# A change to a kernel

A Trainium2 kernel in raw Bass. Each change is traced through the code before it is run; then its result is given, and at the end why.

## The inputs

From the reference program:

~~~python
D_MODEL = 1024
BATCH = 1
SEQ = 256
DEPTH = 2
GRID_W = 64
CTX_LEN = 256
N_HEADS = 8
Q_LORA = 256
KV_LORA = 128
QK_NOPE = 64
QK_ROPE = 32
V_HEAD = 64
ATT_WIDTH = N_HEADS * V_HEAD
ATT_SCALE = (QK_NOPE + QK_ROPE) ** -0.5
ROPE_BASE = 10000.0
Q_BLOCK = 128
FOURIER_WIDTH = 256
POOL_WINDOWS = (2, 4, 8, 16)
POOL_GROUP = 64
POOL_WIDTH = POOL_GROUP * len(POOL_WINDOWS)
N_BRANCH = 3
IN_WIDTH = Q_LORA + KV_LORA + QK_ROPE + FOURIER_WIDTH + POOL_WIDTH + N_BRANCH * D_MODEL
SPLITS = (Q_LORA, Q_LORA + KV_LORA, Q_LORA + KV_LORA + QK_ROPE,
          Q_LORA + KV_LORA + QK_ROPE + FOURIER_WIDTH,
          Q_LORA + KV_LORA + QK_ROPE + FOURIER_WIDTH + POOL_WIDTH)
PEER_HEADS = 8
N_KEYS = 128
N_EXPERTS = N_KEYS * N_KEYS
PEER_QDIM = 256
PEER_TOPK = 16
TOKEN_BLOCK = 128
EPS = 1e-6
DEPTH_2 = 1
HEAD_DIM = 64
ATT_WIDTH_2 = D_MODEL // 2
RWKV_WIDTH = D_MODEL - ATT_WIDTH_2
ATT_HEADS = ATT_WIDTH_2 // HEAD_DIM
RWKV_HEADS = RWKV_WIDTH // HEAD_DIM
AAA_LORA = 64
def setup_inputs(seed=0):
    out = dict(first_inputs(seed))
    for name, value in second_inputs(seed + 1).items():
        if name != "x":
            out[name + "_2"] = value
    return out
def setup_inputs(seed=0):
    import zlib
    import numpy as np
    out = dict(_drawn_inputs(seed))
    spreads = {}
    factors = {'ctx': 3.729,
     'b_mod': 3.685,
     'norm1_g': 5.989,
     'norm2_g': 4.273,
     'b_gate': 8.0,
     'q_norm_g': 8.0,
     'kv_norm_g': 8.0,
     'pool_scale': 7.913,
     'final_g': 2.793,
     'norm1_g_2': 4.937,
     'q_norm_g_2': 8.0,
     'k_norm_g_2': 8.0,
     'w_decay_up_2': 7.856,
     'k_k_2': 5.664,
     'k_a_2': 4.375,
     'lnx_g_2': 8.0,
     'lnx_b_2': 33.274,
     'norm2_g_2': 8.0,
     'peer_w_query_2': 3.573,
     'peer_sub_keys1_2': 3.729,
     'peer_sub_keys2_2': 3.695,
     'peer_u_2': 4.027,
     'peer_v_2': 3.595}
    for name, (base, spread) in spreads.items():
        noise = np.random.default_rng([zlib.crc32(name.encode()), seed]).standard_normal(out[name].shape)
        drawn = base * np.exp(spread * noise) if base else spread * noise
        out[name] = __import__('jax').numpy.asarray(drawn.astype(out[name].dtype))
    for name, factor in factors.items():
        out[name] = (out[name] * factor).astype(out[name].dtype)
    return out
~~~

## The kernel

This version passes the check below. Parts that the changes do not touch are left out, as marked.

~~~python
import math
import numpy as np
import concourse.bass as bass
import concourse.mybir as mybir
from contextlib import ExitStack
F32 = mybir.dt.float32
U32 = mybir.dt.uint32
I32 = mybir.dt.int32
ALU = mybir.AluOpType
ACT = mybir.ActivationFunctionType
AX = mybir.AxisListType.X
M, AD, SU = ALU.mult, ALU.add, ALU.subtract
D = 1024
# ... lines 14 to 18 left out
def const_tables():
# ... lines 20 to 55 left out
    sel = np.zeros((4, 128, 128))
# ... lines 57 to 85 left out
class Mem:
    def __init__(self, arena, *ranges):
        self.arena, self.free = arena, [list(r) for r in ranges]
    def __call__(self, *shape, dt=F32):
        n = int(np.prod(shape))
        for r in self.free:
            if r[1] - r[0] >= n:
                a0 = r[0]
                r[0] += n
                break
        else:
            raise ValueError(f"no room for {shape}: {self.free}")
        a = self.arena[:, a0:a0 + n]
        if dt is not F32:
            a = a.bitcast(dt)
        names = "abcd"[:len(shape)]
        if len(shape) > 1:
            a = a.rearrange(f"p ({' '.join(names)}) -> p {' '.join(names)}", **{c: s for c, s in zip(names[1:], shape[1:])})
        return a
class Walk:
    def __init__(self, e, K):
        self.e, self.K, self.S = e, K, K.S
        self.got, self.put, self.known, self.latest, self.before = {}, {}, {}, None, None
        self.uses = [0] * 8
        self.rings = {k: Ring(v) for k, v in RINGS.items()}
# ... lines 111 to 114 left out
        self.rows, self.units = 0, 0
        self.base, self.shared = 0, 0
        self.halves_in = 0
    def wait_ge(self, sem, value):
        if value > self.known.get(sem.name, 0):
            self.e.wait_ge(sem, value)
            self.known[sem.name] = value
# ... lines 122 to 124 left out
    def inc(self, sem, n=1):
        self.put[sem.name] = self.put.get(sem.name, 0) + n
        self.before, self.latest = self.latest, (sem, self.put[sem.name])
        return sem, n
# ... lines 129 to 135 left out
        self.K.marks[name] = self.latest
    def bank(self, ring=None):
        ring = ring or self.ring
        i = ring.ids[ring.turn % len(ring.ids)]
        ring.turn += 1
        self.uses[i] += 1
        return Bank(i, self.uses[i], self.K.psum[:, 512 * i:512 * i + 512])
    def vacant(self, b):
        return self.S.free[b.i], b.n - 1
    def full(self, b):
        return self.S.full[b.i], b.n
    def drained(self, b):
        return self.S.free[b.i], b.n
    def fill(self, b):
        self.before, self.latest = self.latest, (self.S.full[b.i], b.n)
        return self.S.full[b.i], 1
    def drain(self, b):
        self.before, self.latest = self.latest, (self.S.free[b.i], b.n)
        return self.S.free[b.i], 1
# ... lines 155 to 164 left out
    def weave(self, front, back, rate, rings=("front", "back"), slots=(None, None), done=()):
        ring, slot = self.ring, self.slot
        done, owed, hold, steps, left = set(done), 0.0, 0, 0, True
        def unit():
            self.cost = 1.0
            self.ring = self.rings[rings[1]]
            self.slot = self.slots[slots[1]] if slots[1] else slot
            return next(back, "end")
        need = None
        while True:
            self.ring = self.rings[rings[0]]
            self.slot = self.slots[slots[0]] if slots[0] else slot
            need = next(front, "end")
            if need == "end":
                break
            steps += 1
            owed = min(owed + (rate(steps) if callable(rate) else rate), 8.0)
            while left and ((need and need not in done) or (owed >= 1.0 and steps >= hold)):
                said = unit()
                owed -= self.cost
                self.units += 1
                if said == "end":
                    left = False
                elif said:
                    if said[0] == "after":
                        hold = said[1]
                    else:
                        done.update(said[1:])
            assert not need or need in done or not left, need
        while left:
            left = unit() != "end"
            self.units += 1
        self.ring, self.slot = ring, slot
# ... lines 198 to 202 left out
        for _ in stage:
# ... lines 204 to 222 left out
    def units_of(self, n):
        for _ in range(n):
            yield
# ... lines 226 to 310 left out
    def second_norm(self, t):
        yield from self.units_of(4)
    def z_block(self, t, j):
        yield from self.units_of(2)
    def shift(self, j):
        yield
    def second_rows(self):
        pass
    def attend2(self):
# ... lines 320 to 331 stand in the diff
        pass
    def main(self):
        K, A, NB = self.K, self.K.A, self.K.NB
        GR, BG, BCR, GR2 = K.GR, K.BG, K.BCR, K.GR2
        area = lambda *ranges: Mem(K.arena, *ranges)
# ... lines 337 to 339 left out
        def temps(mem):
            return dict(qt=mem(768), kt=mem(768), kvt=mem(1024), junk=mem(256), rt=mem(3, 128), CQ=mem(2, 128), CK=mem(128))
        def peer_top(mem):
            m = dict(SV=mem(16, 16), SI=mem(16, 16, dt=U32), SF=mem(16, 16), tmp=mem(4, 128), CA=mem(8, 256),
# ... lines 344 to 469 left out
        self.weave(x_second(), self.modhalf(K.H2R, vectors), 0.65, rings=("five", "few"), slots=("two", "third"))
# ... lines 471 to 493 left out
        self.weave(self.gather([0, 1], tables, gelu, [(1, 0, 5), (1, 0, 5)]), queries_then_second(queries), RATE1, done=done)
        self.folded(6)
        self.fence()
        self.slot, self.ring = self.slots["three"], self.rings["wide"]
        self.run(self.second_norm(1))
        for n, j in enumerate(blocks):
# ... lines 500 to 505 left out
        self.second_there()
        def recur_and_first():
            yield from self.recur()
# ... lines 509 to 521 stand in the diff
        self.fence()
        self.ring = self.rings["wide"]
        self.run(self.project(2, 0, K.HT2, area((BG, NB))(512)))
# ... lines 525 to 529 left out
        self.slot, self.ring = self.slots["two"], self.rings["back"]
# ... lines 531 to 540 left out
def heads(a, n=64):
    return a.rearrange("p (h n) -> p h n", n=n)
def eight(a):
    return a.unsqueeze(2).to_broadcast([128, 8, 64])
# ... lines 545 to 548 left out
def groups(a):
    return a.rearrange("p (g h v) -> p g h v", g=2, h=4)
def pairs(a):
    return a.rearrange("p g h v -> p (g h v)")
def part(w, d, c, g):
    return w[64 * d:64 * d + 64, c, 4 * g:4 * g + 4, :].rearrange("p h s -> p (h s)")
def v4(a):
    return a.rearrange("p (h c s) -> p h c s", h=4, c=4)
def at4(w, t, hf):
    return w[:, 4 * t:4 * t + 4, 4 * hf:4 * hf + 4, :].rearrange("p c h s -> p h c s")
def chunks_of(bt, d):
    return [2 * bt, 2 * bt + 1] if d == 0 else [7 - 2 * bt, 6 - 2 * bt]
class Vector(Walk):
    def tt(self, o, a, b, op, inc=None, free=False):
        if not free:
            self.follow(inc)
        self.e.tensor_tensor(o, a, b, op).then_inc(*(inc or self.inc(self.S.vec)))
    def ts(self, o, a, s1, s2, op0, op1, inc=None, free=False):
        if not free:
            self.follow(inc)
        if s2 is None:
# ... lines 570 to 572 left out
    def stt(self, o, a, s, b, op0, op1, inc=None, free=False, accum=None):
# ... lines 574 to 576 left out
    def copy(self, o, a, inc=None):
        self.follow(inc)
        self.e.tensor_copy(o, a).then_inc(*(inc or self.inc(self.S.vec)))
    def red(self, o, a, op, inc=None):
        self.follow(inc)
        self.e.tensor_reduce(o, a, AX, op).then_inc(*(inc or self.inc(self.S.vec)))
    def recip(self, o, a, inc=None):
        self.follow(inc)
        self.e.reciprocal(o, a).then_inc(*(inc or self.inc(self.S.vec)))
    def memset(self, o, v, inc=None):
# ... lines 587 to 592 left out
        K, S = self.K, self.S
# ... lines 594 to 596 left out
        self.tt(K.svb, K.svb, K.cv, M, inc=self.inc(S.silu))
# ... lines 598 to 601 left out
        K, S = self.K, self.S
# ... lines 603 to 608 left out
    def modcols(self, at, cols, j):
        b = self.bank()
        self.wait_ge(*self.full(b))
        self.copy(cols[:, 8 * j:8 * j + 8], b.ap[:, 0:8], inc=self.drain(b))
        yield
    def affine(self, cols, who, HT):
        K = self.K
# ... lines 616 to 621 left out
    def modvec(self, l, at, js):
        K, S = self.K, self.S
        m = 2 if l < 2 else 1
        for j in js:
# ... lines 626 to 629 left out
            self.wait_ge(*self.full(b))
# ... lines 631 to 635 left out
            self.tt(md, b.ap[0:m, :], bias, AD, inc=self.drain(b))
            self.mark(("bias", l, j))
            yield
    def modhalf(self, at, vectors):
        K, S = self.K, self.S
        m = 2 if vectors[0][0] < 2 else 1
        md = K.arena[0:m, at + 1024:at + 1536]
        def finish(n, b):
            self.wait_ge(*self.full(b))
# ... lines 645 to 648 left out
            self.tt(md, b.ap[0:m, :], K.arena[0:m, at + 512 * (n % 2):at + 512 * (n % 2) + 512], AD, inc=self.drain(b))
# ... lines 650 to 665 left out
        S = self.S
# ... lines 667 to 671 left out
        K, S = self.K, self.S
# ... lines 673 to 688 left out
    def tok_major(self, l, c0, n, dst, HTs):
        self.load()
        for i in range(2 * len(HTs)):
            b = self.bank()
            if i % 2 == 0:
                self.wait_ge(*self.full(b))
                self.copy(dst(i), b.ap[:, 0:n], inc=self.drain(b))
# ... lines 696 to 699 left out
        K = self.K
# ... lines 701 to 709 left out
        self.tt(x2, r[2], r[0], AD, inc=turned and self.inc(turned))
    def latents(self, l, m, t, z, QT, KT, VV):
        K, S = self.K, self.S
# ... lines 713 to 727 left out
    def turns(self, l, m, t, z, QT, KT, VV):
        S, n = self.S, t % 2
# ... lines 730 to 736 left out
        if KT is not None:
            kr = z[:, 384:416]
# ... lines 739 to 748 left out
    def attend(self, nk, bufs, QT, kvs, AT):
        K, S = self.K, self.S
# ... lines 751 to 753 left out
        for s in range(19):
# ... lines 755 to 764 left out
            if 2 <= s < 18:
                bt = self.bank(second)
# ... lines 767 to 783 left out
        K = self.K
# ... lines 785 to 852 left out
        S = self.S
# ... lines 854 to 860 left out
    def top16(self, v, ix, src, tmp, b=None):
        e, S, n = self.e, self.S, len(v)
        self.wait_ge(*self.own())
        step = [None] * n
# ... lines 865 to 889 left out
        K, S = self.K, self.S
# ... lines 891 to 932 left out
        K, S = self.K, self.S
# ... lines 934 to 977 left out
        K, S = self.K, self.S
# ... lines 979 to 989 left out
        K, S = self.K, self.S
# ... lines 991 to 1004 left out
        K, S = self.K, self.S
        x, h, rs = K.XR[:, t, :], K.H2[:, t, :], K.small[:, t:t + 1]
        self.norm_scale(rs, D)
        self.stt(x, x, rs, K.final_g, M, M, inc=self.inc(S.final_x))
# ... lines 1009 to 1011 left out
        self.tt(h, h, self.sh, AD, inc=self.inc(S.modulated))
# ... lines 1013 to 1025 left out
    def shift(self, j):
        K = self.K
        n, o = (512, 512 * j) if j < 6 else (256, 3072)
        r = slice(o - 1536, o - 1536 + n)
        banks = [self.bank() for _ in range(4)]
        self.wait_ge(*self.full(banks[3]))
        for t in range(2):
            z, a, c = K.Z2[:, t, o:o + n], K.QN[:, 0:n], K.KN[:, 0:n]
            bp, bn = banks[2 * t], banks[2 * t + 1]
            self.tt(a, bp.ap[:, 0:n], K.MU[:, 0, r], M, inc=self.drain(bp))
            self.tt(c, bn.ap[:, 0:n], K.MU[:, 1, r], M, inc=self.drain(bn))
# ... lines 1037 to 1040 left out
    def attend2(self):
        K, S = self.K, self.S
        ss, mx, nm, rs = K.small[:, 0:8], K.small[:, 8:16], K.small[:, 16:24], K.small[:, 24:32]
        rows = K.rows2
        for t in range(2):
            for c0, dst, g in ((0, K.QN, "q_norm_g_2"), (512, K.KN, "k_norm_g_2")):
# ... lines 1047 to 1057 left out
                self.wait_ge(*self.full(b))
                yield
        inner, out = Ring(self.ring.ids[:-1]), Ring(self.ring.ids[-1:])
        def scores(t, h):
# ... lines 1062 to 1067 left out
            self.wait_ge(*self.full(b))
            self.stt(bi, b.ap[:, 0:256], 0.125, bi, M, AD, inc=self.drain(b))
# ... lines 1070 to 1078 left out
        for t in range(2):
# ... lines 1080 to 1085 left out
            self.wait_ge(*self.full(ab))
            self.wait_ge(S.prob2, 8 * t + 8)
            self.recip(rs, rs)
            self.tt(heads(K.MIX[:, t, 0:512]), heads(ab.ap), eight(rs), M, inc=self.drain(ab))
            yield
    def recur(self):
        K, S = self.K, self.S
        rows, s8, s8b = K.rows2, K.small[:, 40:48], K.small[:, 48:56]
        for t in range(2):
# ... lines 1095 to 1098 left out
            for d in range(2):
                yield
                b = self.bank()
                self.wait_ge(*self.full(b))
                self.tt(K.E_[d], b.ap, rows["w_decay0_2"][:, 512 * d:512 * d + 512], AD, inc=self.drain(b))
                b = self.bank()
                self.wait_ge(*self.full(b))
                self.tt(K.A_[d], b.ap, rows["a_gate0_2"][:, 512 * d:512 * d + 512], AD, inc=self.drain(b))
# ... lines 1107 to 1130 left out
            for hf in range(2):
# ... lines 1132 to 1136 left out
                for dst, f in ((K.AL, v4(K.T2)), (K.BE, v4(K.T1)), (K.KA, v4(K.T1)), (K.RO, at4(K.PI, t, hf))):
                    b = self.bank()
                    yield
                    self.wait_ge(*self.full(b))
                    self.tt(at4(dst, t, hf), f, v4(b.ap), M, inc=self.drain(b))
# ... lines 1142 to 1172 stand in the diff
            self.wait_ge(*self.full(b))
            self.tt(Q, Q, units4(b.ap), AD, inc=self.drain(b))
            self.bank()
            yield
        self.bank()
        self.bank()
        for ci in range(2):
            b = self.bank()
            self.wait_ge(*self.full(b))
            self.tt(q["ve"][:, 2 * ci:2 * ci + 2, :].rearrange("p g (h v) -> p g h v", h=4), groups(b.ap), K.hb4, M, inc=self.drain(b))
        yield
        b = self.bank()
        self.wait_ge(*self.full(b))
        self.tt(Q, Q, units4(b.ap), SU, inc=self.drain(b))
        self.bank()
        self.bank()
        yield
    def first_state(self):
        self.memset(self.K.ST, 0.0, inc=self.inc(self.S.state))
        yield
    def steps(self, bf, bt):
        K, S = self.K, self.S
        for ci in range(2):
            for d in range(2):
# ... lines 1197 to 1213 stand in the diff
        for t in range(2):
            self.wait_ge((S.summed0, S.summed1)[t], 1)
            y = K.psum[:, 512 * (6 + t):512 * (6 + t) + 512]
            self.red(s8, heads(y), AD)
            self.ts(s8, s8, 1.0 / 64, None, M, None)
            self.tt(heads(K.S2), heads(y), eight(s8), SU)
            self.tt(K.S1, K.S2, K.S2, M)
            self.red(s8, heads(K.S1), AD)
# ... lines 1222 to 1224 left out
            self.tt(heads(K.S2), heads(K.S2), eight(s8), M)
# ... lines 1226 to 1232 left out
class Tensor(Walk):
    zs, rows_of, latent_of = {}, {}, {}
    def mm(self, o, l, r, start, stop):
        return self.e.matmul(o, l, r, start=start, stop=stop)
    def turn4(self, b, src, fill=True):
        n = len(src)
        for i, (o, x) in enumerate(src):
            ins = self.e.transpose(o, x, self.K.ident)
            if i == n - 1 and fill:
                ins.then_inc(*self.fill(b))
# ... lines 1243 to 1253 left out
    def total(self, l, b, parts):
# ... lines 1255 to 1258 left out
        self.mm(c.ap[0:m, :], self.K.quad[:, c0:c0 + m], parts, True, True).then_inc(*self.fill(c))
        return c
    def modvec(self, l, at, js):
        K = self.K
        for j in js:
# ... lines 1264 to 1268 left out
            self.quarters(b, w, range(8), True).then_inc(*self.fill(b))
# ... lines 1270 to 1273 left out
    def modhalf(self, at, vectors):
        K, S = self.K, self.S
        parts = K.arena[:, at + 1536:at + 2048]
        last = None
        for l, j in vectors:
            b = self.bank()
            self.wait_ge(*self.vacant(b))
            for half in range(2):
# ... lines 1282 to 1285 left out
                i.then_inc(*(self.fill(b) if half else self.inc(S.half_read)))
# ... lines 1287 to 1297 left out
        K, S = self.K, self.S
# ... lines 1299 to 1304 left out
    def modcols(self, at, cols, j):
        K = self.K
# ... lines 1307 to 1312 left out
        ins.then_inc(*self.fill(b))
        yield
    def modulate(self, l, g, i0, who, HT):
        K, S = self.K, self.S
# ... lines 1317 to 1327 left out
    def tok_major(self, l, c0, n, dst, HTs):
# ... lines 1329 to 1331 left out
        for i in range(2 * len(HTs)):
# ... lines 1333 to 1337 left out
            ins.then_inc(*self.fill(b))
# ... lines 1339 to 1350 left out
        S = self.S
# ... lines 1352 to 1359 left out
    def products(self, l, m, t, z, QT, KT, VV):
        sq = self.sq
        if QT is not None:
            self.wait_ge(*self.drained(self.latent_of[0]))
            for j in range(2):
# ... lines 1365 to 1368 left out
                i.then_inc(*self.fill(bj))
# ... lines 1370 to 1379 left out
        S = self.S
# ... lines 1381 to 1399 left out
    def attend(self, nk, bufs, QT, kvs, AT):
        PT, PB = bufs
        first, second, out = self.attend_rings()
        made = {}
        for s in range(19):
# ... lines 1405 to 1427 left out
            if 2 <= s < 18:
                was = bt if s > 2 else None
                bt = self.bank(second)
# ... lines 1431 to 1441 left out
        K, sq = self.K, self.sq
# ... lines 1443 to 1535 left out
        S = self.S
# ... lines 1537 to 1553 left out
    def peer_first(self, l, t, QA, blk):
        K = self.K
# ... lines 1556 to 1562 left out
        ins.then_inc(*self.fill(b))
        yield
        for _ in range(5):
# ... lines 1566 to 1568 left out
        for _ in range(ha, hb, 4):
            for _ in range(5):
                yield
        for _ in range(6):
# ... lines 1573 to 1579 left out
        K, S = self.K, self.S
# ... lines 1581 to 1603 left out
        for _ in range(3):
            self.row()
    def second_norm(self, t):
        K, S = self.K, self.S
# ... lines 1608 to 1616 left out
    def z_block(self, t, j):
        K = self.K
# ... lines 1619 to 1629 left out
        ins.then_inc(*self.fill(b))
# ... lines 1631 to 1633 left out
    def shift(self, j):
        K = self.K
        n, o = (512, 512 * j) if j < 6 else (256, 3072)
        self.wait_ge(*self.drained(self.zs[1, j]))
        for t in range(2):
            z, other = K.Z2[:, t, o:o + n], K.Z2[:, 1 - t, o:o + n]
# ... lines 1640 to 1644 left out
            ins.then_inc(*self.fill(bp))
# ... lines 1646 to 1649 left out
            ins.then_inc(*self.fill(bn))
        yield
    def attend2(self):
        K, S = self.K, self.S
# ... lines 1654 to 1663 left out
        def scores(t, h):
            b = self.bank(inner)
            self.wait_ge(*self.vacant(b))
            self.mm(b.ap[:, 0:256], K.QT2[0:64, h, 128 * t:128 * t + 128], K.KT2[0:64, h, :], True, True).then_inc(*self.fill(b))
# ... lines 1668 to 1670 left out
        def values(t, h, ab):
# ... lines 1672 to 1680 left out
            if h == 7:
                ins.then_inc(*self.fill(ab))
# ... lines 1683 to 1692 left out
    def recur(self):
        K, S = self.K, self.S
        for t in range(2):
# ... lines 1696 to 1703 left out
            self.mm(b.ap, K.LTT[:, 2, :], K.LW[:, 4, :], True, True).then_inc(*self.fill(b))
            for d in range(2):
                yield
                for i in (0, 1):
                    b = self.bank()
                    self.wait_ge(*self.vacant(b))
                    self.mm(b.ap, K.LTT[0:64, i, :], K.LW[0:64, 2 * i + d, :], True, True).then_inc(*self.fill(b))
            yield
            yield
            self.wait_ge(*self.next(S.decayed, 2))
            for hf in range(2):
# ... lines 1715 to 1723 stand in the diff
                if hf == 0:
                    self.wait_ge(*self.next(S.keys_made))
                for n, src in enumerate((K.KK, K.KKA, K.KD, K.RR)):
                    b = self.bank()
                    self.wait_ge(*self.vacant(b))
                    if n == 3 and hf == 0:
# ... lines 1730 to 1748 stand in the diff
            for n in range(4):
                i = self.mm(b.ap[rows, 128 * n:128 * n + 128], l[:, n, :], r[:, n, :], True, True)
            i.then_inc(*self.fill(b))
            return b
        def turned(w):
            b = self.bank()
            self.wait_ge(*self.vacant(b))
# ... lines 1756 to 1777 stand in the diff
        for l, bl in ((L2, None), (L4, None), (L8, b7)):
            if bl:
                self.wait_ge(*self.drained(bl))
            bq = prod(l, Q)
            bt = turned(rows_.pop())
            yield
            self.wait_ge(*self.drained(bq))
        bx = prod(LO, Q)
        by = self.bank()
        self.wait_ge(*self.vacant(by))
        self.turn4(by, [(by.ap[:, 128 * n:128 * n + 128], Q[:, n, :]) for n in range(4)])
        for c in chunks:
            b = self.bank()
            self.wait_ge(*self.vacant(b))
            self.mm(b.ap, K.selT[:, c % 4, :], K.Z2[:, c // 4, 2560:3072], True, True).then_inc(*self.fill(b))
        yield
        self.wait_ge(*self.drained(bx))
        self.wait_ge(*self.drained(by))
        bq = prod(M2, L2)
# ... lines 1797 to 1863 stand in the diff
            self.wait_ge(*self.next(S.mixed))
            for j in range(2):
# ... lines 1866 to 1869 left out
class Scalar(Walk):
    def act(self, o, i, f, inc=None, scale=1.0, bias=0.0, accum=None, free=False):
# ... lines 1872 to 1874 left out
    def evict(self, b, o, i, scale=1.0):
        self.wait_ge(*self.full(b))
        self.act(o, i, ACT.Copy, scale=scale, inc=self.drain(b))
    def fence(self):
        K, S = self.K, self.S
        self.act(K.token_s, K.token_s2, ACT.Copy, inc=self.inc(S.fence_scalar))
# ... lines 1881 to 1895 left out
        K, S = self.K, self.S
# ... lines 1897 to 1903 left out
        self.act(K.svb, K.cv, ACT.Sigmoid, inc=self.inc(S.silu_sig))
        self.wait_ge(*self.next(S.x_in, 16 * 5))
    def tables(self):
        K, S = self.K, self.S
# ... lines 1908 to 1912 left out
        K, S = self.K, self.S
# ... lines 1914 to 1922 left out
        K, S = self.K, self.S
# ... lines 1924 to 1938 left out
    def modhalf(self, at, vectors):
        K, S = self.K, self.S
# ... lines 1941 to 1945 left out
        def store(n, b):
# ... lines 1947 to 1949 left out
            self.e.dma_start(K.modd[2 * l:2 * l + m, 512 * j:512 * j + 512], K.arena[0:m, at + 1024:at + 1536]).then_inc(*self.inc(S.mod_out[n % 2], 16))
# ... lines 1951 to 1970 left out
        S = self.S
        self.act(junk, x, ACT.Square, accum=o, inc=self.inc(S.norm_squares))
        self.wait_ge(*self.next(S.norm_mean))
        self.act(o, o, ACT.Sqrt, inc=self.inc(S.norm_root))
# ... lines 1975 to 1980 left out
        K, S = self.K, self.S
# ... lines 1982 to 1999 left out
    def latents(self, l, m, t, z, QT, KT, VV):
        K = self.K
        parts = ([(0, 256, 24, 2)] if QT is not None else []) + ([(256, 128, 26, 1)] if KT is not None else [])
        for c0, w, col, nk in parts:
            self.norm_scale(z[:, c0:c0 + w], K.small[:, 8 + c0 // 256:9 + c0 // 256], m["junk"][:, 0:w])
            b = self.bank()
            self.wait_ge(*self.full(b))
            for k in range(nk):
                o = m["CQ"][:, k, :] if nk == 2 else m["CK"]
                self.act(o, b.ap[:, 128 * k:128 * k + 128], ACT.Copy, scale=K.cols2[:, l, col + k:col + k + 1],
                         inc=self.drain(b) if k == nk - 1 else None)
# ... lines 2011 to 2025 left out
    def attend(self, nk, bufs, QT, kvs, AT):
        K, S = self.K, self.S
# ... lines 2028 to 2031 left out
        for s in range(19):
# ... lines 2033 to 2042 left out
            if 2 <= s < 18:
                bt = self.bank(second)
# ... lines 2045 to 2073 left out
        K = self.K
# ... lines 2075 to 2116 left out
        for _ in range(6):
            yield
    def peer_pick(self, t, ha, hb):
        K, S = self.K, self.S
        for _ in range(1 + 5 * len(range(ha, hb, 4)) + 6):
# ... lines 2122 to 2124 left out
        self.act(gt, gt, ACT.Exp, inc=self.inc(S.gate_exp))
# ... lines 2126 to 2131 left out
        K, S = self.K, self.S
# ... lines 2133 to 2162 left out
        K, S = self.K, self.S
# ... lines 2164 to 2170 left out
        K, S = self.K, self.S
# ... lines 2172 to 2189 left out
        for _ in range(4):
# ... lines 2191 to 2193 left out
        K, S = self.K, self.S
# ... lines 2195 to 2226 left out
    def recur(self):
        K, S = self.K, self.S
        s8 = K.small[:, 40:48]
        for t in range(2):
# ... lines 2231 to 2235 left out
            self.wait_ge(*self.full(b))
            self.act(K.LTT[0:64, 0:2, :], b.ap[0:64, 0:256].rearrange("p (a n) -> p a n", n=128), ACT.Copy)
            self.act(K.LTT[:, 2, :], b.ap[:, 256:384], ACT.Copy, inc=self.drain(b))
# ... lines 2239 to 2253 left out
            for hf in range(2):
                b = self.bank()
                self.wait_ge(*self.full(b))
                if hf:
                    self.wait_ge(*self.drained(used))
                self.act(at4(K.PI, t, hf), v4(b.ap), ACT.Exp, scale=-CE)
                self.act(K.T1, b.ap, ACT.Exp, scale=CE, inc=self.drain(b))
                yield
                b = self.bank()
                self.wait_ge(*self.full(b))
                self.act(K.T2, b.ap, ACT.Exp, scale=-CE, inc=self.drain(b))
                yield
# ... lines 2266 to 2271 stand in the diff
        q = K.PD[bf][d]
        pr = slice(64 * d, 64 * d + 64)
# ... lines 2274 to 2292 stand in the diff
            b = self.bank()
            self.evict(b, dst, b.ap.rearrange("p (n e i) -> p n e i", e=2, i=64)[:, :, d, :])
            yield
        power(L2)
        power(M2)
        self.bank()
        self.bank()
        yield
        self.bank()
        b = self.bank()
        self.evict(b, K.TA[bf][pr, :, :], units4(b.ap[pr, :]))
        power(q["tl"])
        yield
    def first_state(self):
# ... lines 2307 to 2318 stand in the diff
        s8 = K.small[:, 40:48]
        for t in range(2):
            self.wait_ge(*self.next(S.var_mean))
# ... lines 2322 to 2326 left out
class Pool(Walk):
    def modhalf(self, at, vectors):
        K, A, S = self.K, self.K.A, self.S
# ... lines 2330 to 2333 left out
        for n, (l, j) in enumerate(vectors):
            cs = slice(512 * j, 512 * j + 512)
# ... lines 2336 to 2345 left out
            self.e.dma_start(K.arena[0:m, at + 512 * (n % 2):at + 512 * (n % 2) + 512],
                             biases[0, cs].partition_broadcast(m)).then_inc(S.sum_bias[n % 2], 16)
# ... lines 2348 to 2350 left out
        K, S = self.K, self.S
# ... lines 2352 to 2377 left out
class Sync(Walk):
# ... lines 2379 to 2389 left out
        K, S = self.K, self.S
        self.e.dma_start(K.K0, K.A["k0"]).then_inc(S.const_in, 16)
        self.e.dma_start(K.cv, K.A["cvec"]).then_inc(S.const_in, 16)
    def modvec(self, l, at, js):
        K, A, S = self.K, self.K.A, self.S
# ... lines 2395 to 2399 left out
        for j in js:
            cs = slice(512 * j, 512 * j + 512)
            if j > 1:
                self.wait_ge(*K.marks["bias", l, j - 2])
            self.e.dma_start(K.arena[0:m, at + 512 * (j % 2):at + 512 * (j % 2) + 512],
                             biases[0, cs].partition_broadcast(m)).then_inc(S.bias_in[j % 2], 16)
# ... lines 2406 to 2440 left out
        K, A, S = self.K, self.K.A, self.S
# ... lines 2442 to 2447 left out
        K, A, S = self.K, self.K.A, self.S
# ... lines 2449 to 2463 left out
        K, A, S = self.K, self.K.A, self.S
# ... lines 2465 to 2470 left out
        K, S = self.K, self.S
# ... lines 2472 to 2482 left out
def memory(nc, ctx, K):
    K.NB = NB = 53200
    K.arena = arena = ctx.enter_context(nc.sbuf_tensor("arena", [128, NB], F32))
    K.psum = ctx.enter_context(nc.psum_tensor("ps", [128, 4096], F32))
    K.modd = nc.dram_tensor("mod_scratch", (5, 6144), F32, kind="Internal").ap()
    keep = Mem(arena, (0, NB))
    here = lambda: keep.free[0][0]
    K.XR, K.CR = keep(2, D), keep(2, D)
    K.K0 = keep(163)
    K.quad = K.K0[:, 160:163]
    K.ident, K.iota = K.K0[:, 16:144], K.K0[:, 144:160]
    K.before, K.after = K.K0[:, 15:143], K.K0[:, 17:145]
    K.small = keep(64)
    K.token_v, K.token_s, K.token_s2 = (K.small[0:1, 60 + i:61 + i] for i in range(3))
    K.token_s2 = K.small[:, 62:63]
    K.token_s = K.small[:, 61:62]
    K.cv, K.svb, K.cols2 = keep(53), keep(53), keep(2, 37)
    K.KE = keep(2048)
# ... lines 2501 to 2503 left out
    K.wbuf = [keep(4096) for _ in range(2)]
    K.BCR = BCR = here()
    K.rowbuf = [keep(D) for _ in range(4)]
    K.H2R = H2R = here()
    K.H2 = keep(4, D)
    K.EI, K.GT = keep(4, 128, dt=I32), keep(4, 128)
    K.GR = GR = here()
    K.BG, K.GR2 = GR + 9728, GR + 4096
    K.wbuf.append(arena[:, GR:GR + 4096])
    gm = Mem(arena, (GR, K.BG))
    K.ds, K.us = [gm(D) for _ in range(ND)], [gm(D) for _ in range(NU)]
    K.dg, K.AA, K.AW = [gm(128) for _ in range(4)], [gm(128) for _ in range(2)], [gm(128) for _ in range(2)]
    K.tpb = gm(512)
    K.HP, K.ap, K.av = K.psum[:, 0:1024], K.psum[:, 1024:1536], K.psum[:, 1536:2048]
    K.routed_at = [(0, 32, 64), (0,), (0, 32, 64), (0,)]
# ... lines 2519 to 2524 left out
    K.KC, c = consts(GROUP1)
    K.kcos, K.ksin = (c[k].rearrange("p (k n) -> p k n", n=256) for k in ("cos", "sin"))
    K.kpool = c["pool"].rearrange("p (g k n) -> p g k n", g=4, k=2)
    K.krc, K.krs = (c[k].rearrange("p (t a e) -> p t a e", t=2, a=2) for k in ("rcos", "rsin"))
    K.K2, c = consts(GROUP2)
# ... lines 2530 to 2533 left out
    zb, rb = K.BG, K.BG + 6656
# ... lines 2535 to 2555 left out
    rest = Mem(arena, (ab + 3072, K.BG), (mb, NB))
    K.E_ = [rest(512) for _ in range(2)]
# ... lines 2558 to 2560 left out
    K.KK, K.KKA, K.KD = (rest(8, 2, 64) for _ in range(3))
    lora = Mem(arena, (H2R, H2R + D))
    K.LT, K.LTT = lora(256), lora(3, 128)
    early = Mem(arena, (BCR, BCR + 2560), (rb + 1024, rb + 4608), (ab + 3072, K.BG), (mb, NB))
    late = Mem(arena, (2048, 4096), (BCR + 2560, H2R), (zb, zb + 2560), (zb + 3328, zb + 3328 + 2560), (ab, ab + 3072))
    def batch(mem):
# ... lines 2567 to 2572 stand in the diff
    K.UE, K.YE = [late(2, 4, 64) for _ in range(2)], [late(2, 4, 64) for _ in range(2)]
    K.S1, K.S2 = late(512), late(512)
def semaphores(nc, ctx):
# ... lines 2576 to 2600 left out
def program(nc, A, out, dbg):
    with ExitStack() as ctx:
# ... lines 2603 to 2608 left out
        def _(eng):
            Vector(eng, K).main()
        @block.tensor
        def _(eng):
            Tensor(eng, K).main()
        @block.scalar
        def _(eng):
            Scalar(eng, K).main()
        @block.gpsimd
        def _(eng):
            Pool(eng, K).main()
        @block.sync
        def _(eng):
# ... lines 2622 to 2667 left out
~~~

## The check

Each version is built for the chip and then run in the instruction-level simulator with its race detector on. The run must end, and the outputs must be finite and agree with the reference within bounds. A version can fail by a data race, a semaphore race, a deadlock, NaN or inf, wrong values, a read of memory that it has not written, or a refusal by the build. The simulator fills memory that was never written with NaN and refuses most reads of bytes that still belong to an earlier tile. The race detector takes semaphore waits and drains, with what follows from them, as order. Queue order serves between TensorE's matmuls and transposes, except in the row-tile case below; on another engine it does not order a compute instruction's write after an earlier compute instruction's read, whatever the distance. It also counts as data races, when nothing orders them, two engines on one PSUM bank and 32-partition quadrant, reads included; two matmuls from different row tiles of one tiling mode into one bank and quadrant; and two Pool instructions in which different Q7 cores both read or both write the same 16 partitions, the cores being counted from each operand's start partition. A wait on an engine's compute instruction covers its earlier compute instructions. Most reads of SBUF or PSUM bytes last written under another tensor's name are refused, padding included.

## Change 1, to the kernel above

~~~diff
--- before.py
+++ after.py
@@ -320,12 +320,14 @@
         yield from self.units_of(4 + 2 * (9 * 6 - 5))
     def recur(self):
         yield from self.units_of(34)
+    def grams(self, bf, bt):
+        yield from self.units_of(5)
     def prep(self, bf, d, chunks):
-        yield from self.units_of(9)
+        yield from self.units_of(8)
     def first_state(self):
         yield
     def steps(self, bf, bt):
-        yield from self.units_of(8)
+        yield from self.units_of(4)
     def close(self):
         yield from self.units_of(2)
     def store(self):
@@ -509,13 +511,14 @@
             self.fence()
             yield from preps(0)
         def preps(bt):
+            yield from self.grams(bt % 2, bt)
             for d in range(2):
                 yield from self.prep(bt % 2, d, chunks_of(bt, d))
         self.weave(recur_and_first(), self.attend2(), 2.0, rings=("step", "attend"))
         self.fence()
         self.run(self.first_state())
         for bt in range(4):
-            self.weave(self.steps(bt % 2, bt), preps(bt + 1) if bt < 3 else iter(()), 2.25, rings=("step", "prep"))
+            self.weave(self.steps(bt % 2, bt), preps(bt + 1) if bt < 3 else iter(()), 5.25, rings=("step", "prep"))
         self.fence()
         self.ring = self.rings["most"]
         self.run(self.close())
@@ -1142,31 +1145,40 @@
                 self.mark("turned")
                 self.turned = self.own()
                 self.scaled_by = b
-    def prep(self, bf, d, chunks):
-        K, S = self.K, self.S
-        L, Mt, L2, M2, L4, M4, L8, Q, LO = K.TMP
-        q = K.PD[bf][d]
-        def masked(b, masks):
+    def grams(self, bf, bt):
+        K = self.K
+        def masked(masks):
+            b = self.bank()
             self.wait_ge(*self.full(b))
             for n, (mi, dst) in enumerate(masks):
                 last = n == len(masks) - 1
                 self.tt(dst, units4(b.ap), K.msk[:, mi, :].unsqueeze(1).to_broadcast([128, 4, 128]), M,
                         inc=self.drain(b) if last else None)
-        masked(self.bank(), ((d, L), (4 + d, LO)))
-        masked(self.bank(), ((1 - d, Mt),))
-        yield
-        self.tt(Q, K.ident.unsqueeze(1).to_broadcast([128, 4, 128]), Mt, SU, inc=self.inc(S.inverse0))
+        for d in range(2):
+            masked(((d, K.GRAM[d]["L"]), (4 + d, K.GRAM[d]["LO"])))
+        yield
+        for d in range(2):
+            masked(((1 - d, K.GRAM[d]["Mt"]),))
+        yield
+        for d in range(2):
+            masked(((6 + d, K.GRAM[d]["LK"]),))
+        yield
+        for name in ("rb", "rk"):
+            for d in range(2):
+                masked(((3 - d, K.PD[bf][d][name]),))
+            yield
+    def prep(self, bf, d, chunks):
+        K, S = self.K, self.S
+        L, Mt, L2, M2, L4, M4, L8, Q, LO = K.TMP
+        q = K.PD[bf][d]
+        self.tt(Q, K.ident.unsqueeze(1).to_broadcast([128, 4, 128]), K.GRAM[d]["Mt"], SU, inc=self.inc(S.inverse0))
         self.bank()
         self.bank()
         yield
-        b = self.bank()
-        masked(b, ((6 + d, K.LK),))
         self.bank()
         self.bank()
         yield
-        masked(self.bank(), ((3 - d, q["rb"]),))
         self.bank()
-        masked(self.bank(), ((3 - d, q["rk"]),))
         yield
         for i in range(3):
             b = self.bank()
@@ -1197,17 +1209,19 @@
                 b = self.bank()
                 self.wait_ge(*self.full(b))
                 self.tt(K.UE[d], groups(b.ap), K.hbn4, M, inc=self.drain(b))
-                yield
+            decay = K.small[:, 8 * ci:8 * ci + 8]
             for d in range(2):
                 pr, c = slice(64 * d, 64 * d + 64), chunks_of(bt, d)[ci]
-                b2, b3 = self.bank(), self.bank()
-                self.wait_ge(*self.full(b2))
-                self.tt(K.ST[pr, :], K.ST[pr, :], b2.ap[pr, :], AD, inc=self.drain(b2))
-                pc = K.PI[pr, c, :, 31 if d == 0 else 0]
-                self.tt(heads(K.ST[pr, :]), heads(K.ST[pr, :]), pc.unsqueeze(2).to_broadcast([64, 8, 64]), M, inc=self.inc(S.state))
-                self.wait_ge(*self.full(b3))
-                self.tt(K.YE[d], groups(b3.ap), K.hb4, M, inc=self.drain(b3))
-                yield
+                self.copy(decay[pr, :], K.PI[pr, c, :, 31 if d == 0 else 0])
+            yield
+            b2, b3 = self.bank(), [self.bank() for _ in range(2)]
+            for d in range(2):
+                self.wait_ge(*self.full(b3[d]))
+                self.tt(K.YE[d], groups(b3[d].ap), K.hb4, M, inc=self.drain(b3[d]))
+            self.wait_ge(*self.full(b2))
+            self.tt(K.ST, K.ST, b2.ap, AD, inc=self.drain(b2))
+            self.tt(heads(K.ST), heads(K.ST), eight(decay), M, inc=self.inc(S.state))
+            yield
     def close(self):
         K, S = self.K, self.S
         s8, rows = K.small[:, 40:48], K.rows2
@@ -1715,9 +1729,9 @@
                 for i0 in (0, 2):
                     b = self.bank()
                     self.wait_ge(*self.vacant(b))
-                    for d in range(2):
-                        for i in range(4):
-                            h = 4 * hf + i
+                    for i in range(4):
+                        h = 4 * hf + i
+                        for d in range(2):
                             ins = self.mm(b.ap[64 * d:64 * d + 64, 128 * i:128 * i + 128], K.E_[d][:, 64 * h:64 * h + 64], K.tri[:, i0 + d, :], True, True)
                     ins.then_inc(*self.fill(b))
                     yield
@@ -1730,19 +1744,29 @@
                         self.wait_ge(*self.next(S.bonus))
                     self.turn4(b, [(b.ap[:, 128 * i:128 * i + 128], src[:, 4 * hf + i, :, :].rearrange("p d c -> p (d c)")) for i in range(4)])
                     yield
+    def grams(self, bf, bt):
+        K = self.K
+        places = [(ci, g) for ci in range(2) for g in range(2)]
+        self.grammed = []
+        for l, r in ((K.AL, K.BE), (K.BE, K.AL), (K.AL, K.KA), (K.BE, K.RO), (K.KA, K.RO)):
+            banks = [self.bank() for _ in range(2)]
+            for b in banks:
+                self.wait_ge(*self.vacant(b))
+            for n, (ci, g) in enumerate(places):
+                for d in range(2):
+                    c = chunks_of(bt, d)[ci]
+                    i = self.mm(banks[d].ap[:, 128 * n:128 * n + 128], part(l, d, c, g), part(r, d, c, g), True, True)
+                    if n == 3:
+                        i.then_inc(*self.fill(banks[d]))
+            self.grammed.append(banks)
+            yield
     def prep(self, bf, d, chunks):
         K, S = self.K, self.S
         L, Mt, L2, M2, L4, M4, L8, Q, LO = K.TMP
+        L, Mt, LO, LK = (K.GRAM[d][k] for k in ("L", "Mt", "LO", "LK"))
         q = K.PD[bf][d]
         pr = slice(64 * d, 64 * d + 64)
         units = [(c, g) for c in chunks for g in range(2)]
-        def gram(l, r):
-            b = self.bank()
-            self.wait_ge(*self.vacant(b))
-            for n, (c, g) in enumerate(units):
-                i = self.mm(b.ap[:, 128 * n:128 * n + 128], part(l, d, c, g), part(r, d, c, g), True, True)
-            i.then_inc(*self.fill(b))
-            return b
         def prod(l, r, rows=slice(0, 128)):
             b = self.bank()
             self.wait_ge(*self.vacant(b))
@@ -1756,22 +1780,17 @@
             self.turn4(b, [(b.ap[:, 128 * n:128 * n + 128], w[:, c, 4 * g:4 * g + 4, :].rearrange("p h s -> p (h s)"))
                            for n, (c, g) in enumerate(units)])
             return b
-        b1, b2 = gram(K.AL, K.BE), gram(K.BE, K.AL)
-        yield
-        self.wait_ge(*self.drained(b1))
-        self.wait_ge(*self.drained(b2))
+        self.wait_ge(*self.drained(self.grammed[0][d]))
+        self.wait_ge(*self.drained(self.grammed[1][d]))
         b3, b4 = prod(Mt, L), prod(L, Mt)
         yield
-        gram(K.AL, K.KA)
         self.wait_ge(*self.drained(b3))
         self.wait_ge(*self.drained(b4))
         b5, b6 = prod(M2, L2), prod(L2, M2)
         yield
-        gram(K.BE, K.RO)
         self.wait_ge(*self.drained(b5))
         self.wait_ge(*self.drained(b6))
         b7 = prod(M4, L4)
-        bk = gram(K.KA, K.RO)
         yield
         self.wait_ge(*self.next(S.inverse0))
         rows_ = [K.AL, K.BE, K.KA]
@@ -1797,67 +1816,71 @@
         self.wait_ge(*self.drained(bq))
         self.wait_ge(*self.drained(bt))
         prod(K.AR, Q, rows=pr)
-        self.last_prep = prod(K.LK, Q)
+        self.last_prep = prod(LK, Q)
         yield
     def first_state(self):
         self.wait_ge(*self.next(self.S.state))
-        self.left, self.states, self.placing = {0: 8, 1: 8}, 0, None
+        self.left, self.states, self.placing = {0: 8, 1: 8}, 0, []
         yield
     def steps(self, bf, bt):
         K, S = self.K, self.S
+        q = K.PD[bf]
+        pr = [slice(64 * d, 64 * d + 64) for d in range(2)]
+        ug = [[K.UE[d][:, g, :, :].rearrange("p h v -> p (h v)") for g in range(2)] for d in range(2)]
         self.wait_ge(*self.drained(self.last_prep))
         for ci in range(2):
-            made = []
-            for d in range(2):
-                q, pr = K.PD[bf][d], slice(64 * d, 64 * d + 64)
-                b = self.bank()
+            made = [self.bank() for _ in range(2)]
+            for b in made:
                 self.wait_ge(*self.vacant(b))
-                self.wait_ge(S.state, max(1, self.states + d))
-                for g in range(2):
-                    n, cs = 2 * ci + g, slice(256 * g, 256 * g + 256)
-                    self.mm(b.ap[:, cs], K.TA[bf][pr, n, :], K.ST[pr, cs], True, False)
-                    i = self.mm(b.ap[:, cs], q["tl"][:, n, :], q["ve"][:, n, :], False, True)
-                i.then_inc(*self.fill(b))
-                made.append(b)
-                self.place()
-                yield
-            for d in range(2):
-                q, pr, c = K.PD[bf][d], slice(64 * d, 64 * d + 64), chunks_of(bt, d)[ci]
-                b2, b3 = self.bank(), self.bank()
-                ug = [K.UE[d][:, g, :, :].rearrange("p h v -> p (h v)") for g in range(2)]
-                self.wait_ge(*self.vacant(b3))
-                for g in range(2):
-                    n, cs = 2 * ci + g, slice(256 * g, 256 * g + 256)
-                    self.mm(b3.ap[:, cs], part(K.RO, d, c, g), K.ST[pr, cs], True, False)
-                    self.mm(b3.ap[:, cs], q["rk"][:, n, :], q["ve"][:, n, :], False, False)
+            self.states += 1
+            self.wait_ge(S.state, self.states)
+            for g in range(2):
+                n, cs = 2 * ci + g, slice(256 * g, 256 * g + 256)
+                for d in range(2):
+                    self.mm(made[d].ap[:, cs], K.TA[bf][pr[d], n, :], K.ST[pr[d], cs], True, False)
+                for d in range(2):
+                    i = self.mm(made[d].ap[:, cs], q[d]["tl"][:, n, :], q[d]["ve"][:, n, :], False, True)
+                    if g == 1:
+                        i.then_inc(*self.fill(made[d]))
+            self.place()
+            yield
+            b2, b3 = self.bank(), [self.bank() for _ in range(2)]
+            for b in b3:
+                self.wait_ge(*self.vacant(b))
+            for g in range(2):
+                n, cs = 2 * ci + g, slice(256 * g, 256 * g + 256)
+                for d in range(2):
+                    self.mm(b3[d].ap[:, cs], part(K.RO, d, chunks_of(bt, d)[ci], g), K.ST[pr[d], cs], True, False)
+                for d in range(2):
+                    self.mm(b3[d].ap[:, cs], q[d]["rk"][:, n, :], q[d]["ve"][:, n, :], False, False)
+                for d in range(2):
                     if g == 0:
                         self.wait_ge(*self.drained(made[d]))
-                    i = self.mm(b3.ap[:, cs], q["rb"][:, n, :], ug[g], False, True)
-                i.then_inc(*self.fill(b3))
-                self.wait_ge(*self.vacant(b2))
-                for g in range(2):
-                    n, cs = 2 * ci + g, slice(256 * g, 256 * g + 256)
-                    self.mm(b2.ap[pr, cs], q["kr"][:, n, :], q["ve"][:, n, :], True, False)
-                    i = self.mm(b2.ap[pr, cs], q["br"][:, n, :], ug[g], False, True)
-                i.then_inc(*self.fill(b2))
-                self.place()
-                self.placing = b3, c, d
-                yield
-            self.states += 2
+                    i = self.mm(b3[d].ap[:, cs], q[d]["rb"][:, n, :], ug[d][g], False, True)
+                    if g == 1:
+                        i.then_inc(*self.fill(b3[d]))
+            self.wait_ge(*self.vacant(b2))
+            for g in range(2):
+                n, cs = 2 * ci + g, slice(256 * g, 256 * g + 256)
+                for d in range(2):
+                    self.mm(b2.ap[pr[d], cs], q[d]["kr"][:, n, :], q[d]["ve"][:, n, :], True, False)
+                for d in range(2):
+                    i = self.mm(b2.ap[pr[d], cs], q[d]["br"][:, n, :], ug[d][g], False, True)
+            i.then_inc(*self.fill(b2))
+            self.placing = [(b3[d], chunks_of(bt, d)[ci], d) for d in range(2)]
+            yield
         if bt == 3:
             self.place()
     def place(self):
         K, S = self.K, self.S
-        if self.placing is None:
-            return
-        b3, c, d = self.placing
-        self.placing = None
-        self.wait_ge(*self.drained(b3))
-        ti = c // 4
-        self.left[ti] -= 1
-        i = self.mm(K.psum[:, 512 * (6 + ti):512 * (6 + ti) + 512], K.sel[:, c % 4, :], pairs(K.YE[d]), self.left[ti] == 7, self.left[ti] == 0)
-        if self.left[ti] == 0:
-            i.then_inc(*self.inc(S.summed0 if ti == 0 else S.summed1))
+        for b3, c, d in self.placing:
+            self.wait_ge(*self.drained(b3))
+            ti = c // 4
+            self.left[ti] -= 1
+            i = self.mm(K.psum[:, 512 * (6 + ti):512 * (6 + ti) + 512], K.sel[:, c % 4, :], pairs(K.YE[d]), self.left[ti] == 7, self.left[ti] == 0)
+            if self.left[ti] == 0:
+                i.then_inc(*self.inc(S.summed0 if ti == 0 else S.summed1))
+        self.placing = []
     def close(self):
         K, S = self.K, self.S
         for t in range(2):
@@ -2266,6 +2289,11 @@
                 for i in range(4):
                     used = self.bank()
                     yield
+    def grams(self, bf, bt):
+        for _ in range(5):
+            self.bank()
+            self.bank()
+            yield
     def prep(self, bf, d, chunks):
         K = self.K
         L, Mt, L2, M2, L4, M4, L8, Q, LO = K.TMP
@@ -2274,19 +2302,13 @@
         def power(dst):
             b = self.bank()
             self.evict(b, dst, units4(b.ap))
-        self.bank()
-        self.bank()
-        yield
         power(L2)
         power(M2)
         yield
-        self.bank()
         power(L4)
         power(M4)
         yield
-        self.bank()
         power(L8)
-        self.bank()
         yield
         for dst in (q["kr"], q["br"], K.AR):
             self.bank()
@@ -2307,12 +2329,9 @@
         yield
     def steps(self, bf, bt):
         for ci in range(2):
-            for d in range(2):
-                self.bank()
-                yield
-            for d in range(2):
-                self.bank()
-                self.bank()
+            for n in (2, 3):
+                for _ in range(n):
+                    self.bank()
                 yield
     def close(self):
         K, S = self.K, self.S
@@ -2567,6 +2586,9 @@
         return [dict(rb=mem(4, 128), rk=mem(4, 128), tl=mem(4, 128), br=mem(4, 64), kr=mem(4, 64), ve=mem(4, 256)) for _ in range(2)]
     K.TMP = [early(4, 128) for _ in range(9)]
     K.LK, K.AR = early(4, 128), early(4, 64)
+    L, Mt, L2, M2, L4, M4, L8, Q, LO = K.TMP
+    other = Mem(arena, (H2R, H2R + 2 * D))
+    K.GRAM = [dict(L=L, Mt=Mt, LO=LO, LK=K.LK), {k: other(4, 128) for k in ("L", "Mt", "LO", "LK")}]
     K.PD = [batch(early), batch(late)]
     K.TA = [early(4, 128), late(4, 128)]
     K.ST = late(512)
~~~

### Trace

**Step 1. The diff, hunk by hunk.**
- Base class: adds `grams` with 5 units, cuts `prep` from 9 to 8, cuts `steps` from 8 to 4.
- `main`: `preps` calls `grams` before the two `prep` calls, and the weave rate becomes 5.25.
- Vector `prep`: the masking moves into `grams`, which writes `K.GRAM[d]` and `PD[bf][d]["rb"/"rk"]`. `Q` is written at the start of `prep`.
- Vector `steps`: copies decay into `small[:, 0:16]`, writes both YE, then does one ST add and one multiply, with one `S.state` increment per ci.
- Tensor `recur`: swaps the i and d loops.
- Tensor `grams`/`prep`: gram products of both directions alternate into two banks. L, Mt, LO and LK come from `GRAM[d]`.
- Tensor `first_state`, `steps`, `place`: banks per ci go from 6 to 5, `b2` is shared by both directions, and `placing` is a list.
- Scalar: bank counts follow in `grams`, `prep` and `steps`.
- Memory: `GRAM[1]` takes 4 × 512 columns at H2R..H2R+2048.

**Step 2. Do the engines agree on units and banks?**
Each `grams` unit takes two banks on all three engines, 5 units. Tensor `prep` takes 2, 2, 1, then 2 per trip of three, then 4 (bx, by, two selT), then 4 for the tail. Vector takes 2, 2, 1, 2×3, 2+2, 1+2. Scalar takes `power`×2, `power`×2, `power`, (bank, evict)×3, 2+2, and 1 plus two evictions. Reading the last unit exactly: Tensor has `prod(M2, L2)`, one omitted product or turn giving `bt` at most, and the two final ones. Vector has b plus two banks, and Scalar has bank, b and one `power`, so three each; `bt` is then the last trip's `turned`. Yields come to 8 everywhere. `steps` is (2, yield, 3, yield)×2 on each engine. The counts agree.

**Step 3. Row tiles and accumulation bits.**
`part(l, d, c, g)` lies on rows 64d..64d+63 and goes to `banks[d]`, so within one unit the two row tiles do not share a bank. Within a unit the same holds for `made[d]` and `b3[d]`. `b2.ap[pr[d], cs]` uses K = 128 with outputs in separate quadrants. At g = 1 the start on `b2` clears bits over the bank in those quadrants, but the g = 0 groups have already ended. The PSUM page's zero region therefore harms nothing. In `recur` every product is a single group, and the last instruction is still i = 3, d = 1.

**Step 4. ST, UE, YE and the state count.**
`first_state` raises `S.state` to 1, and ci 0 waits for 1. Vector's multiply makes it 2, and ci 1 waits for 2; the last trip (bt 3, ci 1) waits for 8. Vector writes ST after `full(b2)`, whose fill follows every read of ST on Tensor. UE is rewritten after the next `full(made[d])`, which follows the `br` products. YE is rewritten after `full(b3[d])`, and `place()` stands before those products. `self.left` falls 8 to 0 for each half over 16 placements. All of these are ordered.

**Step 5. Decay.**
`K.small[:, 0:16]` was used by `attend2`, which ended before the fence. The copies fill both partition halves with [64, 8] each, and `eight(decay)` gives [128, 8, 64]. Shapes and writers are right.

**Step 6. Can three live step banks deadlock?**
Tensor takes `b2`, `b3[0]`, `b3[1]` and waits for both b3 before filling b2. With three ring banks the sequence is made 0,1, then b2 = 2 and b3 = 0,1, which Vector frees from `made`. A ring of two would block. `RINGS` is left out, so this stays unproved and carries no weight.

**Step 7. GRAM[1] memory.**
It overlaps LT and LTT (H2R..H2R+640). `recur` ends before `self.fence()`, and `preps(0)` comes after it. What `attend2` holds near H2R+1024 is in left-out lines.

**Step 8. Reuse of the GRAM buffers over bt.**
Vector writes `GRAM[0]["L"]` after `full` of a gram bank. Tensor issued that gram after the previous bt's `prod(LK, Q)`, so the wait covers those reads.

**Step 9. Which waits left with the removed masks?**
Old Vector `prep` began with `masked(self.bank(), ...)` twice, each a `wait_ge(*self.full(b))` on a gram of this very prep. Only afterwards came the write of `Q`. Those grams followed the previous prep's `prod(K.AR, Q, rows=pr)` and `prod(K.LK, Q)` on Tensor. New `prep` opens with `self.tt(Q, ..., K.GRAM[d]["Mt"], SU, inc=self.inc(S.inverse0))`. `Q` is TMP[7], shared by both directions. What now holds this write for d = 1?

Vector's last waits in prep d = 0 are for `full` of `prod(M2, L2)`, followed by `self.tt(Q, Q, units4(b.ap), SU, inc=self.drain(b))`. After that it only calls `self.bank()` twice and yields. Tensor waits for that drain and only then issues `prod(K.AR, Q, ...)` and `prod(LK, Q)`. Their fills are later than anything Vector has waited for. The follow helper is left out, but it is called with Vector's own increment and tracks its own previous instruction. Nothing printed makes it a wait on Tensor.

**Step 10. Does a steps unit fall between the two preps and supply a wait?**
Back units 1–5 are grams, 6–13 prep d = 0, 14–21 prep d = 1. At rate 5.25 the first front step runs units 1–5 and the second 6–10. The third has owed 5.75 and runs 11–15, and the fourth has 6 and runs 16–21. Units 13 and 14 are adjacent, so no `full` wait of `steps` lies between them. This repeats for bt = 0, 1, 2 of the weave. In `preps(0)`, about 94 of 102 attend2 units are spent by the boundary, so attend2 waits may cover that first instance.

**Step 11. Is d = 0 affected as well?**
Its `Q` write follows `grams`, whose `full` waits cover the earlier Tensor reads. That one closes; the d = 1 one does not. The overwritten `Q` would also spoil TA and tl of direction 0.

**Step 12. Weighing.**
The unordered pair is Vector's write of `Q` for d = 1 against Tensor's reads of `Q` in `prod(K.AR, Q)` and `prod(LK, Q)` for d = 0. It stands on every schedule from the first steps weave on. Wrong values could follow, but the race detector should report first. The ring size and the H2R placement rest on unseen lines and rank lower. The forecast is a data race in SBUF.

Verdict before the run: it fails with a data race (chance of passing: 6 in 100).

### Result

The version failed with a data race.

~~~text
RaceCondition: Single-core race (core 0)
READ(arena) without proper synchronization with prior op WRITE(arena) which is DVE instruction #3026, but this READ is only synchronized with DVE instructions through #3025.
Prior Instruction I-7018 : DVE TensorTensor wait:S[free4]>=130 out=[dt.float32@arena_set+46495:[[53200, 128], [1, 512]]] in=[dt.float32@arena_set+4112:[[53200, 128], [0, 4], [1, 128]], dt.float32@arena_set+23455:[[53200, 128], [1, 512]]] op=AluOpType.subtract  update:S[inverse0]++1
Current Instruction I-15927 :  PE Matmult wait:S[free5]>=125 out=[dt.float32@ps_set+2560:[[4096, 64], [1, 128]]] in=[dt.float32@arena_set+46495:[[53200, 128], [1, 128]], dt.float32@arena_set+48031:[[53200, 128], [1, 64]]] start_tensor_calc=True stop_tensor_calc=True tile_size=(128, 64) tile_position=(0, 0) 
~~~

## Trying a fix

Step 9 found it. I-7018 is Vector's `Q` write for d = 1 at 46495, reading `GRAM[1]["Mt"]` at 23455; I-15927 is `prod(K.AR, Q)` for d = 0, into bank 5's lower 64 partitions. Waiting on the later `prod(LK, Q)` fill covers both reads.

~~~diff
--- before.py
+++ after.py
@@ -1172,4 +1172,6 @@
         L, Mt, L2, M2, L4, M4, L8, Q, LO = K.TMP
         q = K.PD[bf][d]
+        if d == 1:
+            self.wait_ge(*self.full(self.last_prep))
         self.tt(Q, K.ident.unsqueeze(1).to_broadcast([128, 4, 128]), K.GRAM[d]["Mt"], SU, inc=self.inc(S.inverse0))
         self.bank()
@@ -1198,5 +1200,5 @@
         self.tt(Q, Q, units4(b.ap), SU, inc=self.drain(b))
         self.bank()
-        self.bank()
+        self.last_prep = self.bank()
         yield
     def first_state(self):
~~~

The last unit takes three banks on each engine, so Vector's third is the bank of `prod(LK, Q)`, and its fill follows every read of `Q` for d = 0. For d = 0 the `grams` waits already serve. Tensor fills that bank without needing the later `Q` write, so no cycle arises. Bank counts stay unchanged. The remaining risk is a hidden fault: three live step banks, or `GRAM[1]` over the H2R columns. Chance of passing: 85 in 100.

The patched version passed the check.

The pass confirms the missing wait and shows that the ring size and `GRAM[1]`'s place hold in the simulator; the patched version was not run on a chip. It cures the fault: the wait names the last reader of `Q`. It adds no wait for d = 0 and gives up only the unsafe overlap of the d = 1 write with those reads. The printed lines show no second place to mend.

## Why change 1 failed

The deciding rule is that a scratch buffer may be rewritten only after a wait that covers its last reads on another engine. By the check's rule, a wait on `prod(LK, Q)` covers the earlier product. Before the change, the waits in the two `masked(self.bank(), ...)` calls protected `Q`.

The Trainium skill's architecture overview says engines run independently unless semaphores join them, so a chip could feed direction 1's matrix to direction 0's products (not run).

The trace in hindsight. The forecast was right. Step 9 decided it by listing the waits that left with the masks, and step 10's unit count holds: 5, 5, 5 and 6, with units 13 and 14 in one front step. Step 2 first gives Tensor's tail 4 banks and allows for an omitted product. Both are false: the printed lines show three banks, `prod(M2, L2)`, `prod(K.AR, Q, rows=pr)` and `prod(LK, Q)`, as the step itself ends by counting, so its conclusion holds.

Steps 6 and 7 left the ring size and `attend2`'s use of memory near H2R open. The patched version passes with both unchanged, which settles them for the simulator. Step 10's cover for the first instance rests on left-out `attend2` lines.

To carry over. When waits are hoisted out of a repeated stage into one shared pre-stage, check for each scratch buffer the stage still rewrites whether a hoisted wait was what held that write behind another engine's reads from the previous repetition.
